# A change to a kernel

A Trainium2 kernel in raw Bass. Each change is traced through the code before it is run; then its result is given, and at the end why.

## The inputs

From the reference program:

~~~python
D_MODEL = 1024
BATCH = 1
SEQ = 512
DEPTH = 2
N_MIXERS = 2
N_RWKV = (DEPTH + N_MIXERS - 1) // N_MIXERS
N_MLA = DEPTH // N_MIXERS
NORM_EPS = 1e-6
RWKV_HEAD = 64
RWKV_HEADS = D_MODEL // RWKV_HEAD
DECAY_LORA = 64
ICLR_LORA = 64
VRES_LORA = 32
GATE_LORA = 160
GN_EPS = 64e-5
MLA_HEADS = 16
QK_NOPE = 64
QK_ROPE = 32
V_HEAD = 64
Q_LORA = 384
KV_LORA = 256
ROPE_THETA = 10000.0
Q_BLOCK = 128
N_EXPERTS = 16
EXPERT_FF = 1024
EC_CAPACITY = 2
kernel_name = 'hybrid_rwkv7_mla_ecmoe_encoder'
~~~

The reference program's inputs, by name, type and shape:

~~~text
x: float32 [1, 512, 1024]
positions: int32 [1, 512]
norm_mix_g: float32 [2, 1024]
norm_ffn_g: float32 [2, 1024]
rw_mu: float32 [1, 6, 1024]
rw_wr: float32 [1, 1024, 1024]
rw_wk: float32 [1, 1024, 1024]
rw_wv: float32 [1, 1024, 1024]
rw_wo: float32 [1, 1024, 1024]
rw_w0: float32 [1, 2, 1024]
rw_w1: float32 [1, 2, 1024, 64]
rw_w2: float32 [1, 2, 64, 1024]
rw_a0: float32 [1, 2, 1024]
rw_a1: float32 [1, 2, 1024, 64]
rw_a2: float32 [1, 2, 64, 1024]
rw_g1: float32 [1, 1024, 160]
rw_g2: float32 [1, 160, 1024]
rw_kk: float32 [1, 1024]
rw_ka: float32 [1, 1024]
rw_rk: float32 [1, 16, 64]
rw_gn_g: float32 [1, 1024]
rw_gn_b: float32 [1, 1024]
rw_v0: float32 [0, 1024]
rw_v1: float32 [0, 1024, 32]
rw_v2: float32 [0, 32, 1024]
mla_w_in: float32 [1, 1024, 672]
mla_q_norm_g: float32 [1, 384]
mla_kv_norm_g: float32 [1, 256]
mla_w_uq: float32 [1, 384, 1536]
mla_w_ukv: float32 [1, 256, 2048]
mla_q_head_g: float32 [1, 96]
mla_k_head_g: float32 [1, 96]
mla_w_o: float32 [1, 1024, 1024]
moe_router: float32 [2, 1024, 16]
moe_w_gate: float32 [2, 16, 1024, 1024]
moe_w_up: float32 [2, 16, 1024, 1024]
moe_w_down: float32 [2, 16, 1024, 1024]
~~~

## The kernel

This version passes the check below. Parts that the changes do not touch are left out, as marked.

~~~python
from contextlib import ExitStack
import numpy as np
import concourse.bass as bass
from concourse import mybir
F32 = mybir.dt.float32
I32 = mybir.dt.int32
ALU = mybir.AluOpType
ACT = mybir.ActivationFunctionType
AX = mybir.AxisListType.X
P = 128
D = 1024
S = 512
NT = S // P
ND = D // P
# ... lines 15 to 33 left out
NE = 16
FF = 1024
CAP = 2 * S // NE
NB = 8
# ... lines 38 to 42 left out
    def __init__(self, order, count=(0,) * NB):
        self.at, self.count = {}, list(count)
# ... lines 45 to 49 left out
def trunk(nc, a):
    with ExitStack() as ctx:
        sem = lambda name: ctx.enter_context(nc.semaphore(name))
        sb = lambda name, shape, dt=F32: ctx.enter_context(nc.sbuf_tensor(name, shape, dt))
        ARENA = 54 * 1024
        arena = sb("arena", [P, ARENA])
        ident = sb("ident", [P, P])
# ... lines 57 to 77 left out
        all_banks = ctx.enter_context(nc.psum_tensor("banks", [P, NB * 512], F32))
        ps = [all_banks[:, b * 512:(b + 1) * 512] for b in range(NB)]
# ... lines 80 to 84 left out
        x_sb = common(NT, D)
# ... lines 86 to 158 left out
        ssum = tiny(4)
# ... lines 160 to 165 left out
        h_tok = moe(NT, D)
        xeT = moe(ND, 2 * CAP)
# ... lines 168 to 176 left out
        aff = tiny(NT * (NE + 2)).rearrange("p (t e) -> p t e", t=NT)
        slot = tiny(NT * (NE + 2)).rearrange("p (t e) -> p t e", t=NT)
# ... lines 179 to 182 left out
        gain_ffn = fin(D)
        early_work, late_work = fin((NT - 1) * P), fin(P)
        early_top, late_top = fin(CAP), fin(CAP)
        limit, wide_limit = fin(2), fin(2, P)
        upto, every = fin(P), fin(P)
        above = fin(2, NT, NE)
        lgT, router_pad, sel, gcol = fin(S), fin(ND, 32), fin(NE), fin(ND)
        logit = fin(NT, NE)
        iota_i = fin(CAP).bitcast(I32)
        token_i = fin(NT).bitcast(I32)
# ... lines 193 to 233 left out
        full = [sem(f"bank_full{b}") for b in range(NB)]
        free = [sem(f"bank_free{b}") for b in range(NB)]
        sq_ready = sem("squares_summed")
        rstd_ready = sem("rstd_ready")
        h_ready = sem("h_ready")
# ... lines 239 to 260 left out
        x_ready = sem("x_ready")
        router_ready = sem("router_ready")
        logit_ready = sem("logit_ready")
        limit_ready = sem("limit_ready")
        aff_ready = sem("aff_ready")
        above_ready = sem("above_ready")
        iota_ready = sem("iota_ready")
# ... lines 268 to 289 left out
        norm_sems = banks + [sq_ready, rstd_ready, h_ready]
# ... lines 291 to 293 left out
        route_sems = banks + [sq_ready, rstd_ready, h_ready, x_ready, router_ready, logit_ready, limit_ready, aff_ready, above_ready, iota_ready]
# ... lines 295 to 349 left out
        def open_job(pe, jobs, name):
            b, n = jobs[name]
            if n > 1:
                pe.wait_ge(free[b], n - 1)
            return ps[b]
        def job_full(eng, jobs, name):
            b, n = jobs[name]
            eng.wait_ge(full[b], n)
            return ps[b]
        def job_read(eng, jobs, name):
            b, n = jobs[name]
            eng.wait_ge(free[b], n)
        def by_row(v):
            return v.rearrange("p (q k) -> p q k", k=4)
# ... lines 364 to 485 left out
        def prep_act(act, piece, jb, u):
# ... lines 487 to 489 left out
            if piece[0] == "k":
                b = job_full(act, jb, ("k", u))
                act.wait_ge(cols_ready, nth(jb, u))
                nc.scalar.activation(kraw, b[:, :], ACT.Square, scale=pc[:, V_KK:V_KK + 1]).then_inc(ksq_ready, 1)
# ... lines 494 to 570 left out
        def start_pe(pe):
            for t in range(NT):
                if t == 2:
                    pe.wait_ge(ld_vec, 16 * 8)
                    b = open_job(pe, pj, "cols")
                    nc.tensor.transpose(b[:, 0:V_N * ND], vec_rows[0:V_N * ND, :], ident[0:V_N * ND, 0:V_N * ND]).then_inc(full[pj["cols"][0]], 1)
                pe.wait_ge(h_ready, t + 1)
                for i in range(2):
# ... lines 579 to 581 left out
                    last.then_inc(full[pj[("tr", t, i)][0]], 1)
# ... lines 583 to 619 left out
            for k in range(ND):
                last = nc.tensor.matmul(b[k % 4 * 32:k % 4 * 32 + 32, :], g1_sb[:, k, P:GATE], xmix_g[:, k, :], start=(k < 4), stop=(k >= 4),
                                        skip_group_check=True)
# ... lines 623 to 628 left out
        def start_act(act):
            for t in range(NT):
                act.wait_ge(ld_x[t], 16)
                nc.scalar.activation(early_tok[:, t, :], x_sb[:, t, :], ACT.Square, accum_out=ssum[:, t:t + 1]).then_inc(sq_ready, 1)
            act.wait_ge(sq_ready, NT)
# ... lines 634 to 653 left out
        def start_pool(pool):
            masks_pool(pool)
            for t in range(NT):
                pool.wait_ge(sq_ready, t + 1)
                nc.gpsimd.tensor_scalar(ssum[:, t:t + 1], ssum[:, t:t + 1], 1.0 / D, NORM_EPS, ALU.mult, ALU.add)
                pool.drain()
                nc.gpsimd.tensor_tensor(rstd4[:, t:t + 1], ssum[:, t:t + 1], mhalf[:, 0:1], ALU.pow).then_inc(rstd_ready, 1)
# ... lines 661 to 666 left out
        def start_dve(dve):
            def normed(t):
# ... lines 669 to 671 left out
                nc.vector.scalar_tensor_tensor(h_rows[:, t, :], x_sb[:, t, :], rstd4[:, t:t + 1], gain_row,
                                               ALU.mult, ALU.mult).then_inc(h_ready, 1)
            def turned(t):
                b = job_full(dve, pj, ("tr", t, 1))
                nc.vector.tensor_copy(hT[:, 4:8, t * P:(t + 1) * P], b[:, :].rearrange("p (k s) -> p k s", k=4)).then_inc(free[pj[("tr", t, 1)][0]], 1)
# ... lines 677 to 796 left out
        def pairs_pe(pe):
            for u in range(NPAIR):
# ... lines 799 to 905 left out
                for m in range(NT):
                    for d in range(2):
                        for h in range(2):
                            last = nc.tensor.matmul(ps[4 + d][half[h], token(2 * m + d)], ktok[d][half[d], m, half[h]], vtok[half[d], m, half[h]],
                                                    start=(m == 0), stop=False, skip_group_check=True)
# ... lines 911 to 915 left out
                for m in range(NT):
                    for d in range(2):
                        for h in range(2):
                            p = 1 - d
                            nc.tensor.matmul(ps[4 + d][half[h], token(2 * m + p)], ktok[d][half[p], m, half[h]], vtok[half[p], m, half[h]],
                                             start=False, stop=False, skip_group_check=True)
# ... lines 922 to 932 left out
                for m in range(NT):
                    for d in range(2):
                        for h in range(2):
                            p = 1 - d
                            last = nc.tensor.matmul(ps[4 + d][half[h], token(2 * m + p)], LRB[d][half[p], h, m, 2, :], PQ[d][half[p], h, m, 1, :],
                                                    start=False, stop=False, skip_group_check=True)
# ... lines 939 to 943 left out
                for m in range(NT):
                    for d in range(2):
                        for h in range(2):
                            last = nc.tensor.matmul(ps[4 + d][half[h], token(2 * m + d)], LRB[d][half[d], h, m, 2, :], PQ[d][half[d], h, m, 1, :],
                                                    start=False, stop=False, skip_group_check=True)
# ... lines 949 to 959 left out
                def out_part(mv, st, first):
                    for m in range(NT):
                        for p in range(2):
                            for h in range(2):
                                last = nc.tensor.matmul(ys[h][half[p ^ h], token(m)], st(half[p], h, m), mv(half[p], h, m), start=(first and m == 0),
                                                        stop=False, skip_group_check=True)
                    return last
                def out_state(n):
                    for h in range(2):
                        for d, c in ((0, n), (1, NCH - 1 - n)):
                            last = nc.tensor.matmul(ys[h][half[c % 2 ^ h], token(c // 2)], ZM[d][half[h], c % 2, c // 2, 0, :],
                                                    states[half[h], d, n, :], start=False, stop=(n == NCH - 1), skip_group_check=True)
                        if n == NCH - 1:
                            last.then_inc(full[rj[("y", h, u)][0]], 1)
                for n in range(1, NCH):
                    for d in range(2):
                        pe.wait_ge(state_ready[d], (NCH - 1) * u + n)
                        c = (n, NCH - 1 - n)[d]
                        if n < NCH - 1:
                            for h in range(2):
                                last = nc.tensor.matmul(ps[4 + d][half[h], token(c)], ZM[d][half[h], c % 2, c // 2, 1, :], states[half[h], d, n, :],
                                                        start=False, stop=(n == NCH - 2), skip_group_check=True)
                            last.then_inc(chain_ready[d] if n < NCH - 2 else full[rj[("N", d, u)][0]], 1)
                    if n == 1:
                        nc.tensor.matmul(ps[rj[("g", u)][0]][:, :], g2b_sl[0:GATE - P, :], gate_b[0:GATE - P, :], start=False,
# ... lines 985 to 1005 left out
        def y_square(act, n):
            act.wait_ge(ycen_ready, n)
            nc.scalar.activation(ysq, ytok_flat, ACT.Square).then_inc(ysq_ready, 1)
        def y_feature(act, bank, n, pair):
            act.wait_ge(full[bank], n)
            nc.scalar.activation(ytok_flat, ps[bank][:, :], ACT.Identity, bias=cols[:, bass.ds(pair + V_GNB * ND, 1)],
# ... lines 1012 to 1015 left out
        def pairs_act(act):
            act.wait_ge(mix_ready, 6 * ND)
            for u in range(NPAIR):
                more = u < NPAIR - 1
                def turned(name, dst):
                    b = job_full(act, rj, (name, u))
                    nc.scalar.copy(dst, b[:, :] if len(dst.shape) == 2 else by_head(b[:, :])).then_inc(free[rj[(name, u)][0]], 1)
# ... lines 1023 to 1026 left out
                turned("vt", flat(vtok))
                turned_heads(0)
                turned("bt0", feature_major(LRB[0], 2))
                turned("kt0", flat(ktok[0]))
# ... lines 1031 to 1036 left out
                def keys_values():
                    b = rj[("x0", u)][0]
                    job_full(act, rj, ("x0", u))
                    for d in range(2):
                        for h in range(2):
                            last = nc.scalar.copy(AQ[d][:, h, :, 1, :], ps[b + h][:, d * NT * CH:(d + 1) * NT * CH].rearrange("p (m j) -> p m j", j=CH))
                    last.then_inc(free[b], 1)
                move_first(0)
                turned("bt1", feature_major(LRB[1], 2))
                turned("kt1", flat(ktok[1]))
# ... lines 1047 to 1083 left out
                for n in range(NCH - 1):
# ... lines 1085 to 1089 left out
                    last = nc.scalar.activation(states[:, 1, n + 1, :], ps[rj[("N", 1, u)][0]][:, token(c)], ACT.Identity,
# ... lines 1091 to 1116 left out
        def pairs_pool(pool):
            for u in range(NPAIR):
                for d in range(2):
# ... lines 1120 to 1122 left out
                    nc.gpsimd.tensor_tensor(unit, unit, bc(eye.unsqueeze(1), P, 2 * NT, CH), ALU.add)
                    pool.drain()
                    nc.gpsimd.tensor_tensor(first[d].rearrange("p h m j -> p (h m) j"), unit,
                                            bc(level_mask[:, LEVELS, :].unsqueeze(1), P, 2 * NT, CH), ALU.mult).then_inc(blocks_ready, 1)
# ... lines 1127 to 1129 left out
        def y_centre(dve):
            nc.vector.tensor_reduce(stat, y3, AX, ALU.add)
# ... lines 1132 to 1134 left out
            nc.vector.tensor_tensor(y3, y3, bc(stat.unsqueeze(2), P, 8, HEAD), ALU.subtract).then_inc(ycen_ready, 1)
        def y_variance(dve, n):
            dve.wait_ge(ysq_ready, n)
            nc.vector.tensor_reduce(stat2, ysq.rearrange("p (g v) -> p g v", v=HEAD), AX, ALU.add).then_inc(yvar_ready, 1)
        def y_scale(dve, n):
            dve.wait_ge(yrstd_ready, n)
            nc.vector.tensor_tensor(ysq.rearrange("p (g v) -> p g v", v=HEAD), y3, bc(rstd8.unsqueeze(2), P, 8, HEAD), ALU.mult).then_inc(ynorm_ready, 1)
# ... lines 1142 to 1153 left out
        def pairs_dve(dve):
            for u in range(NPAIR):
                more = u < NPAIR - 1
                def masked(kind, d, dst):
                    for h in range(2):
                        name = (kind, d, h, u)
                        b = job_full(dve, rj, name)
                        nc.vector.tensor_tensor(dst[:, h, :, 0:2, :].rearrange("p m a j -> p m (a j)"), b[:, :].rearrange("p (m x) -> p m x", m=NT),
                                                bc(strict_incl[d].rearrange("p a j -> p (a j)").unsqueeze(1), P, NT, P), ALU.mult).then_inc(free[rj[name][0]], 1)
# ... lines 1163 to 1186 left out
                def part_added(t, z):
                    b = job_full(dve, rj, ("part", t, z))
                    xs = x_sb[:, t, z * 512:(z + 1) * 512]
                    nc.vector.tensor_tensor(xs, xs, b[:, :], ALU.add).then_inc(free[rj[("part", t, z)][0]], 1)
                for lv in range(LEVELS):
# ... lines 1192 to 1196 left out
                    for d in range(2):
                        name = ("X", lv, d, u)
                        job_full(dve, rj, name)
                        nc.vector.tensor_tensor(Xm[d].rearrange("p (h m) j -> p h m j", h=2), two_banks(name).rearrange("p h (m j) -> p h m j", j=CH),
                                                bc(level_mask[:, lv, :].unsqueeze(1).unsqueeze(1), P, 2, NT, CH), ALU.mult).then_inc(free[rj[name][0]], 1)
# ... lines 1202 to 1231 left out
                for d in range(2):
                    for p in range(2):
                        name = ("ZM", d, p, u)
                        b = job_full(dve, rj, name)[:, :].rearrange("p (m a j) -> p m a j", m=NT, a=2)
                        nc.vector.tensor_tensor(ZM[d][:, p, :, 1, :], b[:, :, 1, :], bc(eye.unsqueeze(1), P, NT, CH), ALU.add)
                        nc.vector.tensor_tensor(ZM[d][:, p, :, 0, :], b[:, :, 0, :],
                                                AR[u % 2][d][:, 1, :, :].rearrange("p (m z) j -> p m z j", z=2)[:, :, p, :], ALU.add).then_inc(free[rj[name][0]], 1)
                for n in range(NCH - 1):
# ... lines 1240 to 1243 left out
                    nc.vector.tensor_scalar(states[:, 0, n + 1, :], ps[rj[("N", 0, u)][0]][:, token(n)], end_dec[u % 2][:, 0, n:n + 1], None,
# ... lines 1245 to 1251 left out
        def low_rank_loads(sp, pair):
            c = bass.ds(pair * P, P)
            sp.dma_start(w2_sl, a["rw_w2"][0].rearrange("e k n -> (e k) n")[:, c]).then_inc(ld_low, 16)
            for e in range(2):
                sp.dma_start(a2_sl[half[1 - e], :], a["rw_a2"][0, e][:, c]).then_inc(ld_low, 16)
        def pair_loads(sp, pair):
            for name in "rkv":
                projection_load(sp, name, pair)
            low_rank_loads(sp, pair)
        def gate_loads(sp, pair):
            c = bass.ds(pair * P, P)
            sp.dma_start(g2a_sl, a["rw_g2"][0][0:P, c]).then_inc(ld_gate, 16)
# ... lines 1264 to 1270 stand in the diff
            order += turns(t)
        ojs = [Jobs(order + routing(2, 3), rj.count)]
        order = []
        for t in range(NT):
            order += [(("out", t, z), (2 * t + z) % 4) for z in range(2)] + turns(t)
        FIRST_OUT_BANK = 7
        NORMED = (NT, 0)
        ojs += [Jobs([(name, FIRST_OUT_BANK if name == ("out", 0, 0) else bank) for name, bank in order + routing(0, 1)])]
        ojs[0].at[("out", *HELD)] = rj[("part", *HELD)]
        tile = lambda t: slice(t * P, (t + 1) * P)
        def out_pe(pe, n):
            oj = ojs[n]
            pe.wait_ge(ld_wo[n], 16)
            def out(t, z, ks=range(ND)):
                first = (EARLY if t < 2 else 0) if n == 0 else (ND - 1 if (t, z) == (0, 0) else 0)
                b = open_job(pe, oj, ("out", t, z)) if first in ks else ps[oj[("out", t, z)][0]]
                for k in ks:
                    last = nc.tensor.matmul(b[:, :], yT[n][:, k, tile(t)], wo_at[n][:, k, z * 512:(z + 1) * 512],
                                            start=(k == first and (n, t, z) != (1, 0, 0)), stop=(k == ND - 1),
# ... lines 1290 to 1311 stand in the diff
                    job_read(pe, oj, ("lg", t))
                    last = nc.tensor.matmul(b[:, t * NE:(t + 1) * NE], lgT[:, tile(t)], sel, start=True, stop=True)
                last.then_inc(full[oj[name][0]], 1)
            def by_expert(name, ts):
                b = open_job(pe, oj, name)
                for t in ts:
                    last = nc.tensor.transpose(b[0:NE, tile(t - ts[0])], aff[:, t, 0:NE], ident[:, :])
                last.then_inc(full[oj[name][0]], 1)
            if n == 0:
                out(2, 0, range(ND - 1))
                last_y_pe(pe)
                part_pe(pe, *HELD, EARLY)
# ... lines 1324 to 1330 left out
                turn_x(0)
                for z in range(2):
                    out(2, z, range(ND - 1, ND))
                logits(0)
                turn_x(1)
                out(3, 0, range(3))
                logits(1)
                turn_x(2)
            else:
                out(0, 0, range(NPAIR - 1, ND))
                out(0, 1)
                pe.wait_ge(router_ready, 1)
                for t in range(1, NT - 1):
                    out(t, 0)
                    turn_x(t - 1)
                    out(t, 1)
                    logits(t - 1)
                out(3, 0, range(3))
                turn_x(2)
            out(3, 0, range(3, 5))
            logits(2)
# ... lines 1352 to 1386 stand in the diff
            def scaled(t):
                act.wait_ge(h_ready, NORMED[n] + t + 1)
                nc.scalar.activation(h_tok[:, t, :], h_tok[:, t, :], ACT.Copy, scale=rstd4[:, t:t + 1]).then_inc(h_done[n], 1)
            def logits(t):
                b = job_full(act, oj, ("lg", t))
                nc.scalar.copy(lgT[:, tile(t)], b[:, 0:P]).then_inc(free[6 + t % 2], 1)
            def exponentials(name, ts, count):
                b = job_full(act, oj, name)
                act.wait_ge(logit_ready, count)
                for t in ts:
                    last = nc.scalar.activation(logit[:, t, :], b[:, t * NE:(t + 1) * NE], ACT.Exp, bias=rmax[:, t:t + 1], scale=rstd4[:, t:t + 1],
                                                accum_out=rsum_t[:, t:t + 1])
                last.then_inc(free[oj[name][0]], 1)
            if n == 0:
                square(0)
                square(1)
                turned(0)
                square(2)
                logits(0)
                scaled(0)
                turned(1)
                logits(1)
                scaled(1)
            else:
                square(0)
                for t in range(1, NT - 1):
                    turned(t - 1)
                    scaled(t - 1)
                    logits(t - 1)
# ... lines 1416 to 1430 stand in the diff
            pool.wait_ge(ld_gcol[layer], 16)
            nc.gpsimd.memset(router_pad[:, :, NE:32], 0.0)
            nc.gpsimd.tensor_tensor(router_pad[:, :, 0:NE], router_sb, gcol.unsqueeze(2).to_broadcast([P, ND, NE]), ALU.mult)
            nc.gpsimd.tensor_tensor(sel, ident[:, 0:NE], ident[:, 32:32 + NE], ALU.add)
            for g in (2, 3):
                pool.drain()
                nc.gpsimd.tensor_tensor(sel, sel, ident[:, 32 * g:32 * g + NE], ALU.add)
            nc.gpsimd.memset(every, 1.0)
            nc.gpsimd.memset(upto, 1.0)
            pool.drain().then_inc(router_ready, 1)
            nc.gpsimd.affine_select(out=upto, in_=upto, compare_op=ALU.is_ge, fill=0.0, base=0, pattern=[[1, P]], channel_multiplier=-1)
            pool.wait_ge(ld_gain[2 * layer + 1], 16)
            def inverse_root(t):
                pool.wait_ge(sq_ready, NORMED[layer] + t + 1)
# ... lines 1445 to 1466 stand in the diff
                dve.wait_ge(ld_x2, 16 * NT)
            def added(t, z):
                b = job_full(dve, oj, ("out", t, z))
                xs = x_sb[:, t, z * 512:(z + 1) * 512]
                nc.vector.tensor_tensor(xs, xs, b[:, :], ALU.add).then_inc(free[oj[("out", t, z)][0]], 1)
                if z:
                    dve.drain().then_inc(x_ready, 1)
            def turned(t):
                b = job_full(dve, oj, ("tr", t, 1))
                nc.vector.tensor_copy(hT[:, 4:8, tile(t)], b[:, :].rearrange("p (k s) -> p k s", k=4)).then_inc(free[5], 1)
            added(0, 0)
            added(0, 1)
            if n == 0:
                added(1, 0)
                added(1, 1)
                turned(0)
                added(2, 0)
                added(2, 1)
                turned(1)
            else:
                for t in range(1, NT - 1):
                    added(t, 0)
                    turned(t - 1)
                    added(t, 1)
            turned(2)
            def largest(t0, t1, name):
                b = job_full(dve, oj, name)
                span = slice(t0, t1)
                nc.vector.tensor_reduce(rmax[:, span], b[:, t0 * NE:t1 * NE].rearrange("p (t e) -> p t e", e=NE), AX, ALU.max)
# ... lines 1496 to 1498 left out
            def shares(t0, t1, name):
                job_read(dve, oj, name)
                span = slice(t0, t1)
                nc.vector.reciprocal(rsum_t[:, span], rsum_t[:, span])
                dve.drain()
                nc.vector.tensor_tensor(aff[:, span, 0:NE], logit[:, span, :], rsum_t[:, span].unsqueeze(2).to_broadcast([P, t1 - t0, NE]),
                                        ALU.mult).then_inc(aff_ready, 1)
            def listed(name, work):
                b = job_full(dve, oj, name)
                nc.vector.tensor_copy(work[0:NE, :], b[0:NE, 0:work.shape[-1]]).then_inc(free[oj[name][0]], 1)
                dve.drain()
            def early_round(r):
                top = early_top[0:NE, 8 * r:8 * r + 8]
                nc.vector.max(top, early_work[0:NE, :])
                dve.drain()
                nc.vector.match_replace(early_work[0:NE, :], top, early_work[0:NE, :], -1.0)
                dve.drain()
            largest(0, NT - 1, "sel_early")
# ... lines 1517 to 1542 stand in the diff
            v = a["x"][0].rearrange("(t p) d -> p t d", p=P)
            for t in ts:
                sp.dma_start(x_sb[:, t, :], v[:, t, :]).then_inc(s[t], 16)
        def load_gain(sp, n):
            layer, which = divmod(n, 2)
            g = a[("norm_mix_g", "norm_ffn_g")[which]][layer:layer + 1, :]
            sp.dma_start(gain_ffn if which else gain_row, g.to_broadcast([P, D])).then_inc(ld_gain[n], 16)
        def load_router(sp, layer):
            sp.dma_start(router_sb, a["moe_router"][layer].rearrange("(k p) n -> p k n", p=P)).then_inc(ld_router[layer], 16)
            sp.dma_start(gcol, a["norm_ffn_g"][layer].rearrange("(k p) -> p k", p=P), allow_slow_non_contiguous=True).then_inc(ld_gcol[layer], 16)
        def route_dve(dve, layer):
            oj = ojs[layer]
            merged = late_work[0:NE, 0:CAP]
            nc.vector.tensor_tensor(merged, early_top[0:NE, :], late_top[0:NE, ::-1], ALU.max)
# ... lines 1557 to 1579 stand in the diff
            dve.drain()
            nc.vector.tensor_tensor(slot[:, :, 0:NE], slot[:, :, 0:NE], logit, ALU.add)
            dve.drain().then_inc(routed[layer], 1)
            picks(dve, 0)
        def picks(dve, first):
            ranks = iota_s.unsqueeze(1).unsqueeze(1).to_broadcast([P, NT, 2, CAP])
            of = lambda v: v[:, :, first:first + 2].unsqueeze(3).to_broadcast([P, NT, 2, CAP])
            by_expert = lambda v: v.rearrange("p t (e c) -> p t e c", e=2)
            nc.vector.tensor_tensor(by_expert(pick), ranks, of(slot), ALU.is_equal).then_inc(pick_ready, 1)
        PAIRS = NE // 2
        COMB = [7, 5, 6, 7, 5, 6, 7, 5]
        LAST_COMB = [7, 2, 3, 4, 6, 5, 7, 2]
        add_at = lambda i, j: divmod(j, 2) if i < PAIRS - 1 else (j % NT, j // NT)
# ... lines 1593 to 1601 left out
        xjs = [Jobs(order, oj.count) for oj in ojs]
        h_dram = a["out"][0]
        FIRST_REFILL, COLUMNS = RING, CPP * PAIRS - 4
        PIECES = {FIRST_REFILL: [(0, slice(0, 2)), (1, slice(2, 4))], COLUMNS: [(2 + h, slice(4 * h, 4 * h + 4)) for h in range(2)]}
        for c in range(1, 4):
            PIECES[COLUMNS + c] = [(4 * c + q, slice(2 * q, 2 * q + 2)) for q in range(4)]
# ... lines 1608 to 1630 left out
        def gather_half_pe(pe, z, xj):
            b = open_job(pe, xj, ("x", 0, z))
            for t in range(NT):
                for k in range(4):
                    last = nc.tensor.matmul(b[:, k * P:(k + 1) * P], h_tok[:, t, (4 * z + k) * P:(4 * z + k + 1) * P], pick[:, t, :],
                                            start=(t == 0 and k == 0), stop=(t == NT - 1), skip_group_check=True)
            last.then_inc(full[z], 1)
        def combination_pe(pe, i, xj):
            b = open_job(pe, xj, ("comb", i))
            for t in range(NT):
                last = nc.tensor.transpose(b[:, t * P:(t + 1) * P], pick[:, t, :], ident[:, :])
            last.then_inc(full[2], 1)
        def gather_pe(pe, i, layer):
            xj = xjs[layer]
            pe.wait_ge(ld_rows[layer], 16 * i)
            for z in range(2):
                b = open_job(pe, xj, ("x", i, z))
                for k in range(4):
                    last = nc.tensor.transpose(b[:, k * P:(k + 1) * P], xe_tok[:, (4 * z + k) * P:(4 * z + k + 1) * P], ident[:, :])
                last.then_inc(full[z], 1)
            combination_pe(pe, i, xj)
        def moe_pe(pe, layer):
            xj = xjs[layer]
            gather_first_pe(pe, layer)
            for i in range(PAIRS):
                def chunk_into(name, c, st):
                    g = i * CPP + c
                    b = open_job(pe, xj, name) if c % 2 == 0 else ps[xj[name][0]]
                    for k in range(4):
                        arrived(pe, layer, g, k)
                        for z in range(2):
                            last = nc.tensor.matmul(b[z * CAP:(z + 1) * CAP, :], st[:, k, :],
# ... lines 1663 to 1667 left out
                def columns_into(z, e, ks):
                    name, g = ("columns", z, e), COLUMNS + 2 * z + e
                    b = open_job(pe, xj, name) if 0 in ks else ps[xj[name][0]]
                    for k in ks:
                        arrived(pe, layer, g, k)
                        for q in range(2):
                            last = nc.tensor.matmul(b[q * CAP:(q + 1) * CAP, 0:256], hidT[e][:, k, :],
# ... lines 1675 to 1686 left out
                def up_to_hidden(name, e, c):
                    for h in range(2):
# ... lines 1689 to 1692 left out
                        chunk_into(name, c + h, xeT[:, 4 * h:4 * h + 4, e * CAP:(e + 1) * CAP])
                def down(e, h):
                    chunk_into(("down", i, e), 8 + 2 * e + h, hidT[e][:, 4 * h:4 * h + 4, :])
                def turn_hidden(e):
                    pe.wait_ge(hid_ready, 2 * i + e + 1)
                    b = open_job(pe, xj, ("hid", i, e))
                    for k in range(4):
                        last = nc.tensor.transpose(b[:, k * P:(k + 1) * P], hid[e][:, k * P:(k + 1) * P], ident[:, :])
# ... lines 1701 to 1746 left out
        def moe_act(act, layer):
            xj = xjs[layer]
            for i in range(PAIRS):
                for z in range(2):
                    b = job_full(act, xj, ("x", i, z))
                    nc.scalar.copy(xeT[:, 4 * z:4 * z + 4, :].rearrange("p k s -> p (k s)"), b[:, :]).then_inc(free[z], 1)
                for e in range(2):
# ... lines 1754 to 1756 left out
                    nc.scalar.activation(hid[e].rearrange("p (k q) -> p q k", k=4), by_row(b[:, :]), ACT.Tanh, scale=0.5).then_inc(tanh_ready, 1)
# ... lines 1758 to 1761 left out
                if i == PAIRS - 1:
                    for z in range(2):
                        for e in range(2):
                            name = ("columns", z, e)
                            b = job_full(act, xj, name)
                            nc.scalar.copy(ye[e * CAP:(e + 1) * CAP, z * 512:z * 512 + 256], b[0:CAP, 0:256]).then_inc(free[xj[name][0]], 1)
                    continue
                for e in range(2):
                    b = job_full(act, xj, ("down", i, e))
                    for z in range(2):
                        nc.scalar.copy(ye[e * CAP:(e + 1) * CAP, z * 512:(z + 1) * 512], b[z * CAP:(z + 1) * CAP, :])
# ... lines 1773 to 1780 left out
        def moe_dve(dve, layer):
# ... lines 1782 to 1791 left out
            for i in range(PAIRS):
                b = job_full(dve, xj, ("comb", i))
                nc.vector.tensor_copy(combT, b[:, :]).then_inc(free[2], 1)
                for e in range(2):
                    dve.wait_ge(tanh_ready, 2 * i + e + 1)
                    own = hid[e].rearrange("p (k q) -> p q k", k=4)
                    nc.vector.scalar_tensor_tensor(own, own, 1.0, by_row(ps[3][:, :]), ALU.add, ALU.mult).then_inc(free[3], 1)
                    dve.drain()
                    b = job_full(dve, xj, ("up", i, e))
                    nc.vector.scalar_tensor_tensor(own, own, half_gate[:, e:e + 1], by_row(b[:, :]), ALU.mult, ALU.mult).then_inc(free[4], 1)
# ... lines 1802 to 1806 left out
                for j in range(8):
                    t, z = add_at(i, j)
                    for e in range(2) if i == PAIRS - 1 and t == 0 else ():
                        b = job_full(dve, xj, ("columns", z, e))
                        nc.vector.tensor_copy(ye[e * CAP:(e + 1) * CAP, z * 512 + 256:(z + 1) * 512], b[CAP:P, 0:256]).then_inc(column_half[layer], 1)
                    b = job_full(dve, xj, ("add", i, j))
                    xs = x_sb[:, t, z * 512:(z + 1) * 512]
                    nc.vector.tensor_tensor(xs, xs, b[:, :], ALU.add).then_inc(free[xj[("add", i, j)][0]], 1)
# ... lines 1815 to 1844 left out
        def load_experts(sp, layer):
# ... lines 1846 to 1850 left out
            def store_tokens(t):
                sp.wait_ge(h_done[layer], t + 1)
                sp.dma_start(rows[:, t, :], h_tok[:, t, :]).then_inc(h_stored[layer], 16)
            for t in range(NT - 1):
                store_tokens(t)
            job_full(sp, ojs[layer], ("out", NT - 1, 1))
# ... lines 1857 to 1869 left out
        order = [("cols", 7)] + [(("tr", 0, i), i) for i in range(2)] + [(("tr", 1, i), 2 + i) for i in range(2)]
        order += [(("c", 0, 0), 4), (("c", 0, 1), 6), (("tr", 2, 0), 0), (("tr", 2, 1), 1), (("c", 1, 0), 5), (("c", 1, 1), 6)]
        order += [(("cT", 0, 0), 7), (("cT", 0, 1), 0), (("tr", 3, 0), 2), (("tr", 3, 1), 3), (("c", 2, 0), 4), (("c", 2, 1), 6)]
# ... lines 1873 to 1875 left out
        mj = Jobs(order, xjs[0].count)
        by_block = lambda b: b[:, :].rearrange("p (k s) -> p k s", k=4)
        def mla_in_pe(pe):
            def turn_x(t):
                job_read(pe, xjs[0], ("add", PAIRS - 1, NT + t))
                for i in range(2):
                    b = open_job(pe, mj, ("tr", t, i))
                    for k in range(4):
                        last = nc.tensor.transpose(b[:, tile(k)], x_sb[:, t, tile(4 * i + k)], ident[:, :])
                    last.then_inc(full[mj[("tr", t, i)][0]], 1)
            def down(t):
                for i in range(2):
                    job_read(pe, mj, ("tr", t, i))
# ... lines 1889 to 1893 left out
            def turn_c(t):
                pe.wait_ge(cnorm_ready, t + 1)
                for i, js in enumerate((range(4), range(4, NC))):
                    b = open_job(pe, mj, ("cT", t, i))
                    for n, j in enumerate(js):
                        last = nc.tensor.transpose(b[:, tile(n)], c_tok[:, t, tile(j)], ident[:, :])
# ... lines 1900 to 1907 left out
            nc.tensor.transpose(b[:, 0:NC + ND], norm_rows[0:NC + ND, :], ident[0:NC + ND, 0:NC + ND]).then_inc(full[mj["cols"][0]], 1)
            turn_x(0)
            turn_x(1)
            pe.wait_ge(ld_win, 16)
            down(0)
            turn_x(2)
            down(1)
            turn_c(0)
            turn_x(3)
# ... lines 1917 to 1926 left out
        def mla_in_act(act):
            for t in range(NT):
                job_read(act, xjs[0], ("add", PAIRS - 1, NT + t))
                nc.scalar.activation(early_tok[:, t, :], x_sb[:, t, :], ACT.Square, accum_out=ssum[:, t:t + 1]).then_inc(x_squared, 1)
            for t in range(NT):
# ... lines 1932 to 1936 left out
                nc.scalar.activation(prob[0][:, t, 0:QL], c_tok[:, t, 0:QL], ACT.Square, accum_out=ss_c[:, t:t + 1])
                nc.scalar.activation(prob[1][:, t, 0:KVL], c_tok[:, t, QL:QL + KVL], ACT.Square, accum_out=ss_c[:, NT + t:NT + t + 1])
# ... lines 1939 to 1948 left out
        def mla_in_pool(pool):
# ... lines 1950 to 1955 left out
            for t in range(NT):
                pool.wait_ge(x_squared, t + 1)
                nc.gpsimd.tensor_scalar(ssum[:, t:t + 1], ssum[:, t:t + 1], 1.0 / D, NORM_EPS, ALU.mult, ALU.add)
                pool.drain()
                nc.gpsimd.tensor_tensor(rstd4[:, t:t + 1], ssum[:, t:t + 1], mhalf[:, 0:1], ALU.pow).then_inc(x_rstd, 1)
# ... lines 1961 to 1968 left out
        def mla_in_dve(dve):
            def gained(name, dst, at, n):
                b = job_full(dve, mj, name)
                nc.vector.tensor_tensor(dst, b[:, 0:n * P].rearrange("p (k s) -> p k s", k=n), norm_cols[:, at:at + n].unsqueeze(2).to_broadcast([P, n, P]),
                                        ALU.mult).then_inc(free[mj[name][0]], 1)
            def turned_x(t):
                for i in range(2):
                    gained(("tr", t, i), hT[:, 4 * i:4 * i + 4, tile(t)], NC + 4 * i, 4)
# ... lines 1977 to 1981 left out
            def turned_c(t):
                gained(("cT", t, 0), cT[:, 0:4, tile(t)], 0, 4)
                gained(("cT", t, 1), cT[:, 4:NC, tile(t)], 4, NC - 4)
# ... lines 1985 to 1993 left out
            nc.vector.tensor_tensor(red, pos_f.unsqueeze(2).to_broadcast([P, NT, HALF]), freq.unsqueeze(1).to_broadcast([P, NT, HALF]), ALU.mult)
# ... lines 1995 to 2065 left out
        def keys_act(act, jobs, u, v):
            if u > 0:
                act.wait_ge(full[jobs[("Tk", u - 1, 1)][0]], jobs[("Tk", u - 1, 1)][1])
            for z in range(2):
                b = job_full(act, jobs, ("kv", u, z))
                kv = b[:, :].rearrange("p (g c) -> p g c", g=4)
                nc.scalar.activation(k_sq[:, 4 * z:4 * z + 4, :], kv[:, :, 0:NOPE], ACT.Square).then_inc(keysq_ready, 1)
                nc.scalar.copy(k_tok[:, 4 * z:4 * z + 4, 0:NOPE], kv[:, :, 0:NOPE])
                nc.scalar.copy(v[:, 2 * z:2 * z + 2, :, :].rearrange("p t h v -> p (t h) v"), kv[:, :, NOPE:]).then_inc(free[jobs[("kv", u, z)][0]], 1)
        def queries_act(act, jobs, u):
            if u > 0:
                act.wait_ge(full[jobs[("Tq", u - 1, 1)][0]], jobs[("Tq", u - 1, 1)][1])
            for z in range(2):
                b = job_full(act, jobs, ("q", u, z))
                nc.scalar.activation(q_sq[:, 4 * z:4 * z + 4, :].rearrange("p g c -> p (g c)"), b[:, 0:4 * QK], ACT.Square).then_inc(qksq_ready, 1)
# ... lines 2081 to 2087 left out
        def keys_sum_dve(dve, u):
# ... lines 2089 to 2091 left out
            nc.vector.tensor_tensor(kss.rearrange("p (t h) -> p t h", h=2), kss.rearrange("p (t h) -> p t h", h=2),
                                    krope_ss.unsqueeze(2).to_broadcast([P, NT, 2]), ALU.add).then_inc(qkss_ready, 1)
# ... lines 2094 to 2113 left out
        def queries_dve(dve, jobs, u):
            dve.wait_ge(qksq_ready, 2 * u + 2)
            nc.vector.tensor_reduce(qss, q_sq, AX, ALU.add).then_inc(qkss_ready, 1)
# ... lines 2117 to 2149 left out
        def attn_pe(pe):
            for u in range(NPAIR):
                more = u < NPAIR - 1
                def first_out(ks):
                    for k in ks if not more else ():
# ... lines 2155 to 2158 left out
                        nc.tensor.matmul(ps[aj[("part", 0, 0)][0]][:, :], yT[1][:, k, tile(0)], wo_at[1][:, k, 0:512], start=(k == 0), stop=False,
                                         skip_group_check=True)
# ... lines 2161 to 2275 left out
        def _(pool):
# ... lines 2277 to 2279 left out
            nc.gpsimd.affine_select(out=ident[:, :], in_=ident[:, :], compare_op=ALU.not_equal, fill=1.0,
                                    base=0, pattern=[[-1, P]], channel_multiplier=1)
# ... lines 2282 to 2340 left out
        def _(sp):
# ... lines 2342 to 2355 left out
            sp.wait_ge(h_ready, NT)
# ... lines 2357 to 2403 left out
            for z, g in enumerate(("mla_q_head_g", "mla_k_head_g")):
                sp.dma_start(head_gain[:, z, :], a[g][0:1, :].to_broadcast([P, QK])).then_inc(ld_mla, 16)
# ... lines 2406 to 2423 left out
            for j in range(8):
# ... lines 2425 to 2427 left out
                sp.dma_start(o[:, t, c], x_sb[:, t, c]).then_inc(stored, 16)
# ... lines 2429 to 2446 left out
~~~

## The check

Each version is built for the chip and then run in the instruction-level simulator with its race detector on. The run must end, and the outputs must be finite and agree with the reference within bounds. A version can fail by a data race, a semaphore race, a deadlock, NaN or inf, wrong values, a read of memory that it has not written, or a refusal by the build. The simulator fills memory that was never written with NaN and refuses most reads of bytes that still belong to an earlier tile.

## Change 1, to the kernel above

~~~diff
--- before.py
+++ after.py
@@ -1264,7 +1264,7 @@
             sp.dma_start(g2b_sl[0:GATE - P, :], a["rw_g2"][0][P:GATE, c]).then_inc(ld_gate, 16)
         HELD = (1, 0)
         BEHIND_PAIRS = {(2, 0): 2, (2, 1): 3, (0, 0): 0, (0, 1): 1, (1, 1): 4, (3, 0): 0, (3, 1): 1}
-        routing = lambda a, b: [("sel_early", a), ("at_early", b), ("sel_late", a), ("at_late", b), ("limit", a), ("rank", b)]
+        routing = lambda a, b: [("sel_early", a), ("at_early", b), ("sel_late", a), ("at_late", b), ("limit", a), ("rank", b), ("count", a)]
         turns = lambda t: [(("tr", t, i), 4 + i) for i in range(2)] + [(("lg", t), 6 + t % 2)]
         order = [(("out", t, z), bank) for (t, z), bank in BEHIND_PAIRS.items()]
         for t in range(NT):
@@ -1290,22 +1290,27 @@
                                             skip_group_check=((n, t, z) in ((0, *HELD), (1, 0, 0))))
                 if ND - 1 in ks:
                     last.then_inc(full[oj[("out", t, z)][0]], 1)
+            def turn_half(t, i):
+                b = open_job(pe, oj, ("tr", t, i))
+                for k in range(4):
+                    last = nc.tensor.transpose(b[:, tile(k)], x_sb[:, t, tile(4 * i + k)], ident[:, :])
+                last.then_inc(full[4 + i], 1)
             def turn_x(t):
                 pe.wait_ge(x_ready, t + 1)
                 for i in range(2):
-                    b = open_job(pe, oj, ("tr", t, i))
-                    for k in range(4):
-                        last = nc.tensor.transpose(b[:, tile(k)], x_sb[:, t, tile(4 * i + k)], ident[:, :])
-                    last.then_inc(full[4 + i], 1)
-            def logits(t):
-                for i in range(2):
-                    job_read(pe, oj, ("tr", t, i))
-                b = open_job(pe, oj, ("lg", t))
-                for k in range(ND):
+                    turn_half(t, i)
+            def logits_half(t, i):
+                job_read(pe, oj, ("tr", t, i))
+                b = ps[oj[("lg", t)][0]] if i else open_job(pe, oj, ("lg", t))
+                for k in range(4 * i, 4 * i + 4):
                     g = slice(k % 4 * 32, k % 4 * 32 + 32)
                     last = nc.tensor.matmul(b[g, 0:P], router_pad[:, k, :], hT[:, k, tile(t)], start=(k < 4), stop=(k >= 4),
                                             skip_group_check=True)
-                last.then_inc(full[6 + t % 2], 1)
+                if i:
+                    last.then_inc(full[6 + t % 2], 1)
+            def logits(t):
+                for i in range(2):
+                    logits_half(t, i)
             def select(name, ts):
                 b = open_job(pe, oj, name)
                 for t in ts:
@@ -1352,35 +1357,40 @@
             out(3, 0, range(5, 7))
             select("sel_early", range(NT - 1))
             out(3, 0, range(7, ND))
-            out(3, 1, range(5))
+            out(3, 1, range(2))
             pe.wait_ge(aff_ready, 1)
             by_expert("at_early", range(NT - 1))
-            out(3, 1, range(5, ND))
-            turn_x(3)
-            logits(3)
+            out(3, 1, range(2, 4))
+            job_read(pe, oj, ("out", 3, 0))
+            turn_half(3, 0)
+            out(3, 1, range(4, ND))
+            logits_half(3, 0)
+            pe.wait_ge(x_ready, NT)
+            turn_half(3, 1)
+            logits_half(3, 1)
             select("sel_late", (3,))
             pe.wait_ge(aff_ready, 2)
             by_expert("at_late", (3,))
-            b = open_job(pe, oj, "limit")
-            pe.wait_ge(limit_ready, 1)
-            for i in range(2):
-                last = nc.tensor.transpose(b[:, i * NE:(i + 1) * NE], wide_limit[0:NE, i, :], ident[0:NE, 0:NE])
-            last.then_inc(full[oj["limit"][0]], 1)
+            def to_rows(name, i):
+                b = open_job(pe, oj, name)
+                pe.wait_ge(limit_ready, i + 1)
+                nc.tensor.transpose(b[:, 0:NE], wide_limit[0:NE, i, :], ident[0:NE, 0:NE]).then_inc(full[oj[name][0]], 1)
+            to_rows("limit", 0)
             b = open_job(pe, oj, "rank")
             pe.wait_ge(above_ready, 1)
             rank = b[:, 0:2 * NT * NE].rearrange("p (i t e) -> p i t e", i=2, t=NT)
-            for i in range(2):
-                nc.tensor.matmul(rank[:, i, :, :], upto, above[:, i, :, :], start=(i == 0), stop=False, skip_group_check=True)
-                for t in range(NT - 1):
-                    later = NT - 1 - t
-                    last = nc.tensor.matmul(rank[:, i, t + 1:NT, :], every, above[:, i, t:t + 1, :].to_broadcast([P, later, NE]),
-                                            start=False, stop=(i == 1 and t == NT - 2), skip_group_check=True)
+            nc.tensor.matmul(b[:, 0:2 * NT * NE], upto, above.rearrange("p i t e -> p (i t e)"), start=True, stop=False, skip_group_check=True)
+            for t in range(NT - 1):
+                last = nc.tensor.matmul(rank[:, :, t + 1:NT, :], every, above[:, :, t:t + 1, :].to_broadcast([P, 2, NT - 1 - t, NE]),
+                                        start=False, stop=(t == NT - 2), skip_group_check=True)
             last.then_inc(full[oj["rank"][0]], 1)
+            to_rows("count", 1)
         def out_act(act, n):
             oj = ojs[n]
             def square(t):
                 act.wait_ge(x_ready, t + 1)
-                nc.scalar.activation(h_tok[:, t, :], x_sb[:, t, :], ACT.Square, accum_out=ssum[:, t:t + 1]).then_inc(sq_ready, 1)
+                to = h_tok[:, t, :] if t < NT - 1 else xeT.rearrange("p k s -> p (k s)")
+                nc.scalar.activation(to, x_sb[:, t, :], ACT.Square, accum_out=ssum[:, t:t + 1]).then_inc(sq_ready, 1)
             def turned(t):
                 b = job_full(act, oj, ("tr", t, 0))
                 nc.scalar.copy(hT[:, 0:4, tile(t)], b[:, :].rearrange("p (k s) -> p k s", k=4)).then_inc(free[4], 1)
@@ -1416,15 +1426,12 @@
                     square(t)
             turned(2)
             logits(2)
-            if n == 1:
-                scaled(2)
             exponentials("sel_early", range(NT - 1), 1)
+            scaled(2)
+            turned(3)
             square(3)
-            turned(3)
             logits(3)
             exponentials("sel_late", (3,), 2)
-            if n == 0:
-                scaled(2)
             scaled(3)
         def out_pool(pool, layer):
             pool.wait_ge(ld_router[layer], 16)
@@ -1445,22 +1452,26 @@
                 nc.gpsimd.tensor_scalar(ssum[:, t:t + 1], ssum[:, t:t + 1], 1.0 / D, NORM_EPS, ALU.mult, ALU.add)
                 pool.drain()
                 nc.gpsimd.tensor_tensor(rstd4[:, t:t + 1], ssum[:, t:t + 1], mhalf[:, 0:1], ALU.pow).then_inc(rstd_ready, 1)
-            for t in range(NT):
-                if layer == 1 or t < NT - 1:
-                    inverse_root(t)
-                if layer == 0 and t == NT - 2:
-                    inverse_root(NT - 1)
-                if t == NT - 1:
-                    nc.gpsimd.iota(iota_i, [[1, CAP]], base=1, channel_multiplier=0)
-                    nc.gpsimd.iota(token_i, [[P, NT]], base=0, channel_multiplier=1)
-                    nc.gpsimd.memset(slot[:, :, NE:NE + 2], -1.0)
-                    nc.gpsimd.memset(aff[:, :, NE:NE + 2], 0.0)
-                    pool.drain().then_inc(iota_ready, 1)
+            def gained(t, h):
+                o = slice(h * 512, (h + 1) * 512)
+                nc.gpsimd.tensor_tensor(h_tok[:, t, o].rearrange("p (k q) -> p q k", k=4), by_row(x_sb[:, t, o]),
+                                        by_row(gain_ffn[:, o]), ALU.mult)
+            for t in range(NT - 1):
+                inverse_root(t)
                 for h in range(2):
-                    o = slice(h * 512, (h + 1) * 512)
-                    nc.gpsimd.tensor_tensor(h_tok[:, t, o].rearrange("p (k q) -> p q k", k=4), by_row(x_sb[:, t, o]),
-                                            by_row(gain_ffn[:, o]), ALU.mult)
+                    gained(t, h)
                 pool.drain().then_inc(h_ready, 1)
+            nc.gpsimd.iota(iota_i, [[1, CAP]], base=1, channel_multiplier=0)
+            nc.gpsimd.iota(token_i, [[P, NT]], base=0, channel_multiplier=1)
+            nc.gpsimd.memset(slot[:, :, NE:NE + 2], -1.0)
+            nc.gpsimd.memset(aff[:, :, NE:NE + 2], 0.0)
+            pool.drain().then_inc(iota_ready, 1)
+            job_read(pool, ojs[layer], ("out", NT - 1, 0))
+            gained(NT - 1, 0)
+            pool.wait_ge(x_ready, NT)
+            gained(NT - 1, 1)
+            pool.drain().then_inc(h_ready, 1)
+            inverse_root(NT - 1)
         def out_dve(dve, n):
             oj = ojs[n]
             if n == 0:
@@ -1517,26 +1528,24 @@
             shares(0, NT - 1, "sel_early")
             added(3, 0)
             listed("at_early", early_work)
-            for r in range(3):
+            for r in range(4):
                 early_round(r)
             added(3, 1)
-            early_round(3)
             turned(3)
             early_round(4)
             largest(3, NT, "sel_late")
             dve.sem_inc(hT_read[n], 1)
             shares(3, NT, "sel_late")
-            early_round(5)
             listed("at_late", late_work)
             for r in range(CAP // 8):
                 nc.vector.max(late_top[0:NE, 8 * r:8 * r + 8], late_work[0:NE, :])
-                if r < 2:
-                    nc.vector.max(early_top[0:NE, 8 * r + 48:8 * r + 56], early_work[0:NE, :])
+                if r < 3:
+                    nc.vector.max(early_top[0:NE, 8 * r + 40:8 * r + 48], early_work[0:NE, :])
                 dve.drain()
                 if r < CAP // 8 - 1:
                     nc.vector.match_replace(late_work[0:NE, :], late_top[0:NE, 8 * r:8 * r + 8], late_work[0:NE, :], -1.0)
-                if r < 1:
-                    nc.vector.match_replace(early_work[0:NE, :], early_top[0:NE, 48:56], early_work[0:NE, :], -1.0)
+                if r < 2:
+                    nc.vector.match_replace(early_work[0:NE, :], early_top[0:NE, 8 * r + 40:8 * r + 48], early_work[0:NE, :], -1.0)
                 dve.drain()
             route_dve(dve, n)
         def load_x(sp, s, ts=range(NT)):
@@ -1557,23 +1566,23 @@
             dve.drain()
             nc.vector.tensor_reduce(limit[0:NE, 0:1], merged, AX, ALU.min)
             dve.drain()
+            nc.vector.tensor_copy(wide_limit[0:NE, 0, :], limit[0:NE, 0:1].to_broadcast([NE, P])).then_inc(limit_ready, 1)
             nc.vector.tensor_scalar(early_work[0:NE, 0:CAP], merged, limit[0:NE, 0:1], None, ALU.is_gt)
-            dve.drain()
-            nc.vector.tensor_reduce(limit[0:NE, 1:2], early_work[0:NE, 0:CAP], AX, ALU.add)
-            dve.drain()
-            nc.vector.tensor_copy(wide_limit[0:NE, :, :], limit[0:NE, :].unsqueeze(2).to_broadcast([NE, 2, P])).then_inc(limit_ready, 1)
             dve.wait_ge(iota_ready, 1)
             nc.vector.tensor_copy(iota_s, iota_i)
+            b = job_full(dve, oj, "limit")
+            per_expert = lambda v: v[:, 0:NE].unsqueeze(1).to_broadcast([P, NT, NE])
+            nc.vector.tensor_tensor(above[:, 0, :, :], aff[:, :, 0:NE], per_expert(b), ALU.is_gt)
+            nc.vector.tensor_tensor(above[:, 1, :, :], aff[:, :, 0:NE], per_expert(b), ALU.is_equal).then_inc(above_ready, 1)
+            nc.vector.tensor_reduce(limit[0:NE, 1:2], early_work[0:NE, 0:CAP], AX, ALU.add)
+            dve.drain().then_inc(free[oj["limit"][0]], 1)
+            nc.vector.tensor_copy(wide_limit[0:NE, 1, :], limit[0:NE, 1:2].to_broadcast([NE, P])).then_inc(limit_ready, 1)
             nc.vector.tensor_copy(row_cols[:, :, :, 0], token_i.unsqueeze(2).to_broadcast([P, NT, NE // 2]))
-            b = job_full(dve, oj, "limit")
-            per_expert = lambda i: b[:, i * NE:(i + 1) * NE].unsqueeze(1).to_broadcast([P, NT, NE])
-            nc.vector.tensor_tensor(above[:, 0, :, :], aff[:, :, 0:NE], per_expert(0), ALU.is_gt)
-            nc.vector.tensor_tensor(above[:, 1, :, :], aff[:, :, 0:NE], per_expert(0), ALU.is_equal).then_inc(above_ready, 1)
             nc.vector.tensor_copy(row_cols[:, :, :, 1:3], aff[:, :, 0:NE].rearrange("p t (i c) -> p t i c", c=2))
-            dve.drain()
-            nc.vector.tensor_tensor(logit, above[:, 1, :, :], per_expert(1), ALU.mult).then_inc(free[oj["limit"][0]], 1)
-            dve.drain()
             ranks = job_full(dve, oj, "rank")[:, 0:2 * NT * NE].rearrange("p (i t e) -> p i t e", i=2, t=NT)
+            b = job_full(dve, oj, "count")
+            nc.vector.tensor_tensor(logit, above[:, 1, :, :], per_expert(b), ALU.mult).then_inc(free[oj["count"][0]], 1)
+            dve.drain()
             nc.vector.tensor_tensor(above, above, ranks, ALU.mult).then_inc(free[oj["rank"][0]], 1)
             dve.drain()
             nc.vector.tensor_tensor(slot[:, :, 0:NE], above[:, 0, :, :], above[:, 1, :, :], ALU.add)
~~~

### Trace

1. The diff in order.
 - `routing` gains `("count", a)`, on bank 2 in layer 0 and bank 0 in layer 1.
 - PE splits `turn_x` and `logits` into halves (banks 4, 5, 6/7; `hT`).
 - PE reorders `out(3, 1)`, turns half 0 of token tile 3 after `job_read(out 3,0)`, adds `to_rows` (`wide_limit`, `limit_ready` 1 and 2), and merges the rank matmuls.
 - ACT sends `square(3)` to `xeT`, and moves `scaled(2)` and `turned(3)`.
 - Pool moves the iotas and memsets, gains `h_tok[:,3]` in two halves, and runs `inverse_root(3)` last.
 - DVE redistributes early rounds and drops `early_round(5)`.
 - `route_dve` sends the limit before the count, removes drains, and uses `limit[...,1:2]` later.

2. Does the new job "count" disturb bank counting? In layer 0, bank 2 carries sel_early, limit, count. `open_job` for count waits on `free[2]` at n-1, the increment that limit gives: `dve.drain().then_inc(free[oj["limit"][0]], 1)`. Count's own free comes from the `logit` multiply. `xjs` starts from `oj.count`, so later jobs count one more. Closed.

3. Can PE stall at the half turn? At `job_read(pe, oj, ("out", 3, 0))` PE has finished out(3,0), sel_early and at_early. DVE runs `shares`, then `added(3, 0)`, which needs only out(3,0) full. `turn_half(3, 0)` needs bank 4 freed by ACT `turned(2)`, already issued before `exponentials`. `logits_half(3, 0)` needs ACT `turned(3)`, which follows `scaled(2)`; that waits for `h_ready` at NORMED+3, reached by the pool loop t=0..2. PE then waits `x_ready` NT, given by `added(3, 1)` after four early rounds. There is no cycle. The x half read is complete, since the increment of `free` is on the add itself.

4. Is out(3,1) disturbed by work between its pieces? In layer 0 it is on bank 1, with at_early on 3 and the turn on 4; in layer 1 it is on bank 3, with at_early on 1. The banks differ, so an opening start clears nothing of it. The PSUM page of the Trainium skill limits the clear to one bank and its quadrants. Closed.

5. Is `rstd4[:,3]` ready for ACT `scaled(3)`, when `h_ready` now precedes `inverse_root(3)`? `exponentials("sel_late", (3,), 2)` stands before it and already uses `rstd4` as scale, guarded by `logit_ready` at 2. The wait inside `largest` is in lines 1496 to 1498, left out; the earlier version used that guard for the same operand. `square(3)` precedes `logits(3)` on ACT and pool needs only that, so progress holds.

6. Pool writes. `gained(3, 0)` reads `x_sb[:,3,0:512]` after the add is freed, and the second half after `x_ready` NT. `square(3)` no longer writes `h_tok[:,3]`, so no write collides with pool. `xeT` holds 8*128 = 1024 columns, equal to D. Whether `h_tok[:,3]` or `xeT` shares arena bytes with something still read by out(3,1) is decided by left-out lines. The memsets of `aff` and `slot` columns NE, NE+1 are disjoint from columns 0..NE-1.

7. Top 64 early values: rounds 0..4 give columns 0..39; the loop adds r=0: 40..47, r=1: 48..55, r=2: 56..63, replacing after r=0 and r=1 only. Each pair has a drain. All 64 are filled before `merged`.

8. Rank: `above` is `fin(2, NT, NE)`, contiguous, so `p (i t e)` is 128 columns, one start over the bank, and then t=0..2 add 2x3x16, 2x2x16 and 2x1x16. Sums are as before, with start clearing only once. The matmul operands are in SBUF and the output is within one bank.

9. `to_rows("limit", 0)` waits `limit_ready` 1, on the copy of row 0; `to_rows("count", 1)` waits 2, on the row 1 copy. PE does rank first, needing `above_ready`, which DVE gives before count. DVE waits rank, then count. No cycle.

10. Same-engine order in `route_dve`. The write is `nc.vector.tensor_scalar(early_work[0:NE, 0:CAP], merged, limit[0:NE, 0:1], None, ALU.is_gt)`. The read is `nc.vector.tensor_reduce(limit[0:NE, 1:2], early_work[0:NE, 0:CAP], AX, ALU.add)`. Before, a `dve.drain()` stood between. What stands there now: `dve.wait_ge(iota_ready, 1)`, the `iota_s` copy, `job_full(limit)`, two `above` operations. Does one of these waits cover the write? `iota_ready` comes from pool, independent of it. The limit job is filled by PE after `limit_ready` 1, whose increment is on the `wide_limit` row 0 copy, issued before the `tensor_scalar`. So that wait proves only the earlier copy complete. `above_ready` is not waited on by DVE. The next drain is after the reduce. Nothing that synchronises follows the write before the read.

11. Does the Vector queue itself order them? The VectorE page of the Trainium skill says the pipeline flush does not make a same-engine read-after-write safe, and that a semaphore or an intervening operation removed the stale reads measured. Three operations stand between, so values would probably be right on silicon; that is a measurement and not an ordering edge. The kernel around it drains even with an operation between: the old `above` write, a `row_cols` copy, `dve.drain()`, then the `logit` read. A detector that demands an edge reports `early_work`.

12. Other removed drains: `logit` reads `above[:,1]` after the new `dve.drain()` that frees limit; the `wide_limit` row 1 copy reads `limit` column 1 after that same drain; `above` is overwritten after another drain. Each has its drain; only the `early_work` pair lacks one.

13. Weighing: deadlock, bank counts, top-k and rank arithmetic close. The one unordered pair is the DVE write and read of `early_work[0:16, 0:64]`, present in both layers on every schedule. The forecast is a data race there; the residual doubt is whether the detector accepts the three intervening operations.

Verdict before the run: it fails with a data race (chance of passing: 36 in 100).

### Result

The version failed with a data race.

~~~text
RaceCondition: Single-core race (core 0)
READ(arena) without proper synchronization with prior op WRITE(arena) which is DVE instruction #820, but this READ is only synchronized with DVE instructions through #819.
Prior Instruction I-16055 : DVE TensorScalarPtr out=[dt.float32@arena_set+23552:[[55296, 16], [1, 64]]] in=[dt.float32@arena_set+23936:[[55296, 16], [1, 64]], dt.float32@arena_set+24192:[[55296, 16], [1, 1]]] op0=AluOpType.is_gt reverse0=False op1=AluOpType.bypass reverse1=False apply_transpose=False is_tensor_scalar_addr=False is_scalar_tensor_tensor=False is_tensor_tensor_scan=False negate_second_output=False 
Current Instruction I-16061 : DVE TensorReduce out=[dt.float32@arena_set+24193:[[55296, 16], [1, 1]]] in=[dt.float32@arena_set+23552:[[55296, 16], [1, 64]]] op=AluOpType.add axis=AxisListType.X 
~~~

## Trying a fix

Step 10 found this fault: DVE #820, I-16055, is the is_gt write of early_work (arena 23552, 16 x 64). I-16061 is the reduce reading those bytes, synchronised only through #819. A drain is needed between them; just before the reduce, it leaves both above operations undelayed.

~~~diff
--- before.py
+++ after.py
@@ -1575,4 +1575,5 @@
             nc.vector.tensor_tensor(above[:, 0, :, :], aff[:, :, 0:NE], per_expert(b), ALU.is_gt)
             nc.vector.tensor_tensor(above[:, 1, :, :], aff[:, :, 0:NE], per_expert(b), ALU.is_equal).then_inc(above_ready, 1)
+            dve.drain()
             nc.vector.tensor_reduce(limit[0:NE, 1:2], early_work[0:NE, 0:CAP], AX, ALU.add)
             dve.drain().then_inc(free[oj["limit"][0]], 1)
~~~

The new drain completes the is_gt write before the reduce reads early_work, in both layers. It increments nothing, so the counts of limit_ready, above_ready and the bank semaphores stay as they were, and it waits on no other engine. The remaining risk is a second fault hidden so far: square(3) now writes xeT, whose neighbours in the arena are set by left-out lines, and layer 1 may not have been reached. Passing is likely. Chance of passing: 83 in 100.

The patched version passed the check.

The run confirms the cure under the check; the patched version was not run on a chip. The drain supplies the one missing order and takes back no other part of the change. The forecast's worry, `square(3)` writing `xeT`, raised no fault in this run; the arena layout stays in left-out lines.

## Why change 1 failed

The rule comes from the message: a read must be synchronized with the prior write, even on one engine. The VectorE page of the Trainium skill agrees that the pipeline flush does not make such a read safe. In the kernel before the change a `dve.drain()` directly after the `tensor_scalar` protected the pair.

On a chip harm is unlikely: the same page measured that one intervening Vector operation removes stale reads, and three stand here. That is a measurement, not a guarantee; not run.

The trace in hindsight. Step 10 decided it, with the exact pair, the lost drain, and the finding that the limit wait "proves only the earlier copy complete". Step 11 counts three operations between, which the code confirms: the `iota_s` copy and two writes of `above`. The doubt left in step 13, whether the detector accepts intervening operations as order, is settled: it does not.

Step 2 lists bank 2 of layer 0 incompletely, since ("out", 2, 0) and "sel_late" are there too, but its argument stands. Step 5 rested on left-out lines inside `largest`, and step 6 left arena sharing open. The patched version keeps both arrangements and passed, which settles them for this check only.

To carry over. When a change removes a drain between a Vector write and a Vector read, find which instruction carries the increment behind each remaining wait: one attached to an instruction issued before the write does not cover the write, and operations in between do not satisfy this checker.
